# A change to a kernel

A Trainium2 kernel in raw Bass. Each change is traced through the code before it is run; then its result is given, and at the end why.

## The inputs

From the reference program:

~~~python
D_MODEL = 1024
BATCH = 1
SEQ = 1024
DEPTH = 2
GRID_W = 64
CTX_LEN = 256
D_MIX = 2 * D_MODEL
SSD_HEADS = 16
SSD_HEAD_DIM = 64
SSD_WIDTH = SSD_HEADS * SSD_HEAD_DIM
SSD_GROUPS = 4
SSD_HPG = SSD_HEADS // SSD_GROUPS
SSD_STATE = 128
SSD_GN = SSD_GROUPS * SSD_STATE
SSD_XBC = SSD_WIDTH + 2 * SSD_GN
SSD_DT = 2 * SSD_HEADS
SSD_CHUNK = 128
SHORT_CONV = 3
DIFF_HEADS = 4
DIFF_DIM = 64
DIFF_WIDTH = DIFF_HEADS * 2 * DIFF_DIM
DIFF_SCALE = DIFF_DIM ** -0.5
Q_BLOCK = 128
ROPE_BASE = 10000.0
ROPE_FREQS = DIFF_DIM // 4
HY_WIDTH = D_MIX - SSD_WIDTH - DIFF_WIDTH
HY_ORDER = 2
HY_BANDS = 16
HY_EMB = 1 + 2 * HY_BANDS
HY_HIDDEN = 64
HY_DECAY_FAST = 0.3
HY_DECAY_SLOW = 1.5
HY_DECAY_TARGET = 1e-2
HY_MIN_DECAY = math.log(HY_DECAY_TARGET) / HY_DECAY_SLOW
HY_MAX_DECAY = math.log(HY_DECAY_TARGET) / HY_DECAY_FAST
IN_SIZES = (SSD_WIDTH, SSD_XBC, SSD_DT, DIFF_WIDTH, DIFF_WIDTH, DIFF_WIDTH, DIFF_WIDTH, 3 * HY_WIDTH, HY_WIDTH)
N_IN = sum(IN_SIZES)
~~~

The reference program's inputs, by name, type and shape:

~~~text
x: float32 [1, 1024, 1024]
c: float32 [1, 1024]
ctx: float32 [1, 256, 1024]
c_ctx: float32 [1024]
w_ada: float32 [2, 1024, 3072]
b_ada: float32 [2, 3072]
w_in: float32 [2, 1024, 7200]
ssd_conv_w: float32 [2, 3, 2048]
ssd_conv_b: float32 [2, 2048]
ssd_dt_bias: float32 [2, 2, 16]
ssd_a_log: float32 [2, 2, 16]
ssd_d: float32 [2, 16]
ssd_norm_w: float32 [2, 1024]
diff_lambda: float32 [2, 4, 64]
hy_conv_w: float32 [2, 3, 1536]
hy_conv_b: float32 [2, 1536]
hy_w1: float32 [2, 33, 64]
hy_b1: float32 [2, 64]
hy_w2: float32 [2, 64, 64]
hy_b2: float32 [2, 64]
hy_w3: float32 [2, 64, 2048]
hy_b3: float32 [2, 2048]
hy_freq: float32 [2, 64]
hy_bias: float32 [2, 2, 512]
w_out: float32 [2, 2048, 1024]
ln_g: float32 [2, 1024]
ln_b: float32 [2, 1024]
~~~

## The kernel

This version passes the check below. Parts that the changes do not touch are left out, as marked.

~~~python
import math
from contextlib import ExitStack, contextmanager
import numpy as np
import concourse.bass as bass
from concourse import mybir
F32 = mybir.dt.float32
F32R = mybir.dt.float32r
ACT = mybir.ActivationFunctionType
ALU = mybir.AluOpType
AX = mybir.AxisListType
P = 128
D = 1024
KD = D // P
LAT, CTX = 1024, 256
T = CTX + LAT
TT = T // P
CT = CTX // P
DEPTH = 2
GRID_W = 64
HEADS, HD = 16, 64
GROUPS, HPG, NS = 4, 4, 128
AH, AD = 4, 64
HYW = 512
ORDER = 2
BANDS, EMB, HID = 16, 33, 64
D_MIX = 2048
KM = D_MIX // P
SSD_TILES = HEADS * HD // P
# ... lines 29 to 31 left out
BANK = 512
GW = 512
SIN_RANGE = 1.5 * 2.0 ** 23
Z0, XBC0, DT0, Q0, K0, V0, GD0, HP0, GH0, N_IN = 0, 1024, 3072, 3104, 3616, 4128, 4640, 5152, 6688, 7200
# ... lines 36 to 41 left out
    row, col = tok // GRID_W, tok % GRID_W
# ... lines 43 to 107 left out
def stage(nc, *names):
    with ExitStack() as ctx:
        sems = [ctx.enter_context(nc.semaphore(n)) for n in names]
        yield ctx, sems
        nums = sorted(s.num for s in sems)
        starts = [n for n in nums if n - 1 not in nums]
        for first in starts:
            last = first
            while last + 1 in nums:
                last += 1
            nc.all_engine_barrier(sems_to_clear=range(first, last + 1))
def sb(nc, ctx, name, shape, dtype=F32):
    return ctx.enter_context(nc.sbuf_tensor(name, list(shape), dtype))
def ps(nc, ctx, name, cols):
    return ctx.enter_context(nc.psum_tensor(name, [P, cols], F32))
PASSES = ((0, 0), (1, 0), (0, 1))
def halves(lo, n):
    return [(c, min(BANK, n - c)) for c in range(lo, n, BANK)]
def norm_stage(nc, tag, u_hi, u_lo, ident, src_lat, src_ctx, c, c_ctx, w_ada, b_ada, mod_dram):
    NCH = 3 * D // GW
    with stage(nc, tag + "c_in", tag + "wada0", tag + "wada1", tag + "bada", tag + "cond_ready",
# ... lines 129 to 144 left out
        pT = ps(nc, ctx, tag + "pT", BANK)
        px = ps(nc, ctx, tag + "px", 4 * BANK)
        batches = [list(range(CT)), list(range(CT, CT + 4)), list(range(CT + 4, TT))]
        with nc.Block() as block:
# ... lines 149 to 166 left out
            def _(act):
# ... lines 168 to 174 left out
                for b in batches:
                    for k in range(KD):
                        act.wait_ge(xT_ready, n + 1)
                        w = len(b) * P
                        scale = modT[:, KD + k, (b[0] >= CT):(b[0] >= CT) + 1]
# ... lines 180 to 248 left out
def repeat(engine, times, body):
    if times == 1:
        body(0)
    else:
        with engine.Fori(0, times) as turn:
            body(turn)
def project_stage(nc, tag, u_hi, u_lo, w_in, runs, convs, swap, cos_d, sin_d):
# ... lines 256 to 269 stand in the diff
        taps = sb(nc, ctx, tag + "taps", [P, 4, n_taps])
        cos = sb(nc, ctx, tag + "cos", [P, LAT])
        sin = sb(nc, ctx, tag + "sin", [P, LAT])
        acc = ps(nc, ctx, tag + "acc", 6 * BANK)
        sw = ps(nc, ctx, tag + "sw", 2 * BANK)
        STG_LAT = CTX + 2
        plan, base, shaped, silus = [], 0, 0, 0
        for kind, col, groups, t0, dst, crow in runs:
            plan.append((kind, col, groups, t0, dst, crow, base, shaped, silus))
# ... lines 279 to 282 left out
        with nc.Block() as block:
            @block.sync
            def _(sp):
# ... lines 286 to 289 left out
                def load_tables():
                    sp.dma_start(cos[:], cos_d).then_inc(tables_in, 16)
                    sp.dma_start(sin[:], sin_d).then_inc(tables_in, 16)
                    with nc.allow_non_contiguous_dma(reason="conv taps onto the partitions"):
                        at = 0
# ... lines 295 to 322 left out
            def _(pe):
                pe.sem_inc(acc_ready, 2)
                for kind, col, groups, t0, dst, crow, base, shaped, silus in plan:
                    def group(g):
                        for i in range(4):
# ... lines 328 to 336 left out
                            mm.then_inc(acc_ready, 1)
                            if kind == "rope":
                                pe.wait_ge(acc_free, base + 4 * g + i + 3)
                                if shaped or i:
                                    pe.wait_ge(finished, shaped + 4 * g + i)
                                for c, w in halves(0, LAT):
                                    mm = pe.matmul(sw[:, c:c + w], swap[:, :], stg[:, STG_LAT + c:STG_LAT + c + w], start=True, stop=True)
                                mm.then_inc(swapped, 1)
                    repeat(pe, groups, group)
# ... lines 346 to 353 stand in the diff
                            act.wait_ge(acc_ready, base + 4 * g + i + 3)
                            act.wait_ge(stored[s], 16 * (base // 2 + 2 * g + i // 2 + 1))
                            if kind == "gate":
                                act.activation(fin[:, s, t0:T], acc[:, a:a + T - t0], ACT.Silu).then_inc(acc_free, 1)
                                act.wait_ge(acc_free, base + 4 * g + i + 3)
                            else:
                                if kind == "rope" and t0 == 0:
                                    act.activation(fin[:, s, 0:CTX], acc[:, a:a + CTX], ACT.Copy, scale=gain).then_inc(ctx_copied, 1)
                                elif t0 == 0:
# ... lines 363 to 368 stand in the diff
                            act.dma_start(dst[bass.ds(P * (4 * g + i), P), t0:T], fin[:, s, t0:T]).then_inc(stored[s], 16)
                    repeat(act, groups, group)
                for s in range(2):
                    act.wait_ge(stored[s], 16 * (n_tiles // 2 + 1))
            @block.vector
            def _(dve):
                dve.memset(zero[:], 0.0)
                dve.memset(stg[:], 0.0).then_inc(pad_ready, 1)
                dve.wait_ge(pad_ready, 1)
                dve.wait_ge(tables_in, 64 * len(convs) + 32)
                steps = 0
                for kind, col, groups, t0, dst, crow, base, shaped, silus in plan:
                    if kind == "gate":
                        continue
                    def group(g):
                        first = steps
                        for i in range(4):
                            s, n = i % 2, 2 * (4 * g + i)
                            dve.wait_ge(acc_free, base + 4 * g + i + 3)
                            if kind == "rope":
                                dve.tensor_tensor(fin[:, s, CTX:T], stg[:, STG_LAT:STG_LAT + LAT], cos[:], ALU.mult).then_inc(conv_step, 1)
                                dve.wait_ge(swapped, shaped + 4 * g + i + 1)
# ... lines 391 to 396 stand in the diff
                            def tap(j):
                                return taps[:, j, bass.ds(tile, 1)]
                            dve.tensor_scalar(cv[:, lo:], stg[:, lo + 1:T + 2], tap(1), tap(3), ALU.mult, ALU.add).then_inc(conv_step, 1)
                            dve.wait_ge(conv_step, first + n + 1)
                            dve.scalar_tensor_tensor(cv[:, lo:], stg[:, lo:T + 1], tap(0), cv[:, lo:], ALU.mult, ALU.add).then_inc(conv_step, 1)
                            dve.wait_ge(conv_step, first + n + 2)
                            if t0 == 0:
                                dve.scalar_tensor_tensor(fin[:, s, 0:CTX], stg[:, 2:2 + CTX], tap(2), cv[:, 0:CTX], ALU.mult, ALU.add)
                            dve.scalar_tensor_tensor(fin[:, s, CTX:T], stg[:, STG_LAT + 1:STG_LAT + 1 + LAT], tap(2), cv[:, CTX + 1:], ALU.mult, ALU.add).then_inc(finished, 1)
                    repeat(dve, groups, group)
                    steps += 8 * groups
def v_dt_stage(nc, tag, u_hi, u_lo, w_in, tri, ident, dt_bias, a_log, v_d, la_d, small):
    la, dt, to_end, whole = (small[:, i] for i in range(4))
    H2 = 2 * HEADS
    with stage(nc, tag + "wv_in", tag + "wdt_in", tag + "wdt_split", tag + "wv_rounded", tag + "wv_split", tag + "vec_in", tag + "v_mm", tag + "v_copied", tag + "v_out", tag + "dt_mm",
# ... lines 412 to 419 left out
        bias = sb(nc, ctx, tag + "bias", [P, H2])
# ... lines 421 to 427 left out
        N = TT * H2
        flat = "p t h -> p (t h)"
        lam = pl[:, 0:N].rearrange("p (t h) -> p t h", h=H2)
        end = pl[:, BANK:BANK + N].rearrange("p (t h) -> p t h", h=H2)
        with nc.Block() as block:
# ... lines 433 to 494 left out
            def _(dve):
# ... lines 496 to 516 left out
                dve.tensor_copy(la, lam).then_inc(la_ready, 1)
                dve.wait_ge(la_ready, 1)
                dve.tensor_tensor(to_end, end, la, ALU.subtract).then_inc(dve_step, 1)
                dve.wait_ge(laT_mm, 1)
                dve.tensor_copy(laT[:], pt[0:H2, 0:T]).then_inc(laT_ready, 1)
                dve.wait_ge(act_step, 5)
                dve.tensor_tensor(to_end.rearrange(flat), to_end.rearrange(flat), dt.rearrange(flat), ALU.mult).then_inc(dve_step, 1)
# ... lines 524 to 557 stand in the diff
        cst = sb(nc, ctx, tag + "cst", [P, 2])
# ... lines 559 to 683 stand in the diff
                dve.tensor_tensor(lt[:], lv[:, 0:4:2], lv[:, 1:4:2], ALU.mult).then_inc(lam_step, 1)
                dve.wait_ge(lam_step, 2)
                dve.tensor_reduce(lam[:, 0:2], lt[:], AX.X, ALU.add).then_inc(lam_step, 1)
                dve.wait_ge(lam_exp, 1)
                dve.tensor_tensor(lam[:, 1:2], lam[:, 3:4], lam[:, 2:3], ALU.subtract).then_inc(lam_step, 1)
# ... lines 689 to 729 stand in the diff
    BODY = 2
    outs = list(range(first_tile, TT))
    NO = len(outs)
    order = [list(range(TT)), list(range(CT))[::-1] + list(range(CT, TT))[::-1]]
    NSTEP = TT - 1
    with stage(nc, tag + "in0", tag + "in1", tag + "z0_in", tag + "z1_in", tag + "la0_in", tag + "la1_in", tag + "skip_in", tag + "zeroed", tag + "picked", tag + "turned", tag + "x_copied",
               tag + "end_scaled", tag + "dt_scaled", tag + "state_mm", tag + "decayed", tag + "state_ready", tag + "cb_mm", tag + "cb_masked", tag + "seg_ready",
               tag + "dec_ready", tag + "w_ready", tag + "c_scaled", tag + "y_mm", tag + "skipped", tag + "gated", tag + "stored0", tag + "stored1") as (ctx, sems):
        (in0, in1, z0_in, z1_in, la0_in, la1_in, skip_in, zeroed, picked, turned, x_copied, end_scaled, dt_scaled, state_mm, decayed, state_ready, cb_mm, cb_masked, seg_ready,
         dec_ready, w_ready, c_scaled, y_mm, skipped, gated, stored0, stored1) = sems
        group_in, z_in, la_in, stored = (in0, in1), (z0_in, z1_in), (la0_in, la1_in), (stored0, stored1)
# ... lines 741 to 744 left out
        o_s = sb(nc, ctx, tag + "o", [P, BODY, XT, T])
# ... lines 746 to 756 left out
        part = sb(nc, ctx, tag + "part", [P, XT, P])
        pT = ps(nc, ctx, tag + "pT", 2 * BANK)
        pS = ps(nc, ctx, tag + "pS", 2 * BANK)
        pC = ps(nc, ctx, tag + "pC", 2 * BANK)
        pY = ps(nc, ctx, tag + "pY", 2 * BANK)
        steps = [(d, order[d][n], order[d][n + 1]) for n in range(NSTEP) for d in range(2)]
        needed = list(dict.fromkeys(c for _, c, _ in steps))
        def turns(engine, body):
            with engine.Fori(0, GROUPS // BODY) as turn:
                def groups():
                    for hh in range(BODY):
                        body(hh, BODY * turn + hh, turn)
                groups()
        with nc.Block() as block:
            @block.sync
            def _(sp):
# ... lines 773 to 775 left out
                def load_group(gr):
# ... lines 777 to 779 left out
                    t0 = first_tile * P
# ... lines 781 to 784 left out
                def store_group(gr):
                    hh, t0 = gr % BODY, first_tile * P
# ... lines 787 to 806 left out
            def _(pe):
                pe.wait_ge(zeroed, 1)
                def body(hh, gr, turn):
                    pe.wait_ge(group_in[hh], 48 * (turn + 1))
                    for p, c in enumerate(needed):
                        pe.wait_ge(x_copied, TT * gr + p + 1)
                        b = (p % 2) * BANK
                        cols = slice(c * P, (c + 1) * P)
                        for n in range(XT):
                            pe.transpose(pT[:, b + n * P:b + (n + 1) * P], xT[:, hh, n, cols], ident[:, :])
                        pe.transpose(pT[:, b + XG:b + XG + P], bT[:, hh, cols], ident[:, :]).then_inc(turned, 1)
                    for n, (d, c, nxt) in enumerate(steps):
                        pe.wait_ge(end_scaled, TT * gr + needed.index(c) + 1)
                        pe.wait_ge(state_ready, 2 * NSTEP * gr + n + 1)
                        pe.matmul(pS[:, d * BANK:d * BANK + XG], tok[:, c, XG:XG + P], xend[:, c, d].rearrange("p h e -> p (h e)"),
                                  start=True, stop=True).then_inc(state_mm, 1)
                    def outputs(i):
                        c, b = outs[i], (i % 2) * BANK
                        if i == 0:
                            pe.wait_ge(state_ready, 2 * NSTEP * (gr + 1) + 2)
                        pe.wait_ge(dt_scaled, NO * gr + i + 1)
                        pe.wait_ge(w_ready, NO * gr + i + 1)
                        pe.wait_ge(c_scaled, NO * gr + i + 1)
                        pe.wait_ge(gated, NO * gr + i + 1)
                        for j in range(HPG):
                            out = pY[HD * (j % 2):HD * (j % 2 + 1), b + (j // 2) * P:b + (j // 2 + 1) * P]
                            for d in range(2):
                                pe.matmul(out, xdt[:, c, d, j], seg[:, i % 2, d, j], start=(d == 0), stop=False)
                                mm = pe.matmul(out, state[:, d, c, j], cs[:, i % 2, d * HPG + j], start=False, stop=(d == 1))
                        mm.then_inc(y_mm, 1)
                    for i in range(NO + 1):
                        if i < NO:
                            c = outs[i]
                            pe.wait_ge(cb_masked, NO * gr + i + 1)
                            pe.matmul(pC[:, (i % 2) * BANK:(i % 2) * BANK + P], bT[:, hh, c * P:(c + 1) * P], cT[:, hh, c * P:(c + 1) * P],
                                      start=True, stop=True).then_inc(cb_mm, 1)
                        if i >= 1:
                            outputs(i - 1)
# ... lines 845 to 849 left out
                def body(hh, gr, turn):
                    for p, c in enumerate(needed):
                        act.wait_ge(turned, TT * gr + p + 1)
                        act.activation(tok[:, c], pT[:, (p % 2) * BANK:(p % 2) * BANK + XG + P], ACT.Copy).then_inc(x_copied, 1)
                    for i in range(NO):
                        act.wait_ge(seg_ready, NO * gr + i + 1)
                        act.activation(seg[:, i % 2].rearrange("p d h l -> p (d h l)"), seg[:, i % 2].rearrange("p d h l -> p (d h l)"), ACT.Exp).then_inc(dec_ready, 1)
                        act.activation(cs[:, i % 2].rearrange("p h l -> p (h l)"), la_b[:, i % 2].rearrange("p d h l -> p (d h l)"), ACT.Exp).then_inc(dec_ready, 1)
# ... lines 858 to 860 left out
                def body(hh, gr, turn):
                    pool.wait_ge(picked, gr + 1)
                    def scale(dst, kind, c):
                        x = tok[:, c, 0:XG].rearrange("p (h e) -> p h e", h=HPG).unsqueeze(1).to_broadcast([P, 2, HPG, HD])
                        return pool.tensor_tensor(dst[:, c], x, mine[:, hh, kind, c].unsqueeze(3).to_broadcast([P, 2, HPG, HD]), ALU.mult)
                    for p, c in enumerate(needed):
                        pool.wait_ge(x_copied, TT * gr + p + 3)
                        scale(xend, 2, c).then_inc(end_scaled, 1)
                    for c in outs:
                        scale(xdt, 1, c).then_inc(dt_scaled, 1)
                    for i in range(NO):
                        c = outs[i]
                        pool.wait_ge(dec_ready, 2 * (NO * gr + i) + 2)
                        pool.tensor_tensor(cs[:, i % 2], cs[:, i % 2],
                                           cT[:, hh, c * P:(c + 1) * P].unsqueeze(1).to_broadcast([P, 2 * HPG, P]), ALU.mult).then_inc(c_scaled, 1)
# ... lines 876 to 914 left out
                    def gate(i):
                        at, c = NO * gr + i, outs[i]
                        cols, b = slice(c * P, (c + 1) * P), (i % 2) * BANK
                        dve.wait_ge(y_mm, at + 3)
                        dve.wait_ge(gated, at + 2)
                        if i == 0:
                            dve.wait_ge(z_in[hh], 16 * (turn + 1))
                        for n in range(XT):
                            last = dve.scalar_tensor_tensor(part[:, n], xT[:, hh, n, cols], d_s[:, bass.ds(XT * gr + n, 1)], pY[:, b + n * P:b + (n + 1) * P], ALU.mult, ALU.add)
                        last.then_inc(skipped, 1)
                        dve.wait_ge(skipped, at + 1)
                        dve.tensor_tensor(o_s[:, hh, :, cols], part[:], zT[:, hh, :, cols], ALU.mult).then_inc(gated, 1)
# ... lines 927 to 938 left out
        self.engine, self.sem, self.n = engine, sem, 0
# ... lines 940 to 945 left out
    def scale(self, out, a, s):
        self.engine.tensor_scalar(out, a, s, None, ALU.mult).then_inc(self.sem, 1)
        self.n += 1
# ... lines 949 to 1019 left out
    for at, k in ((0, 1), (4, 3), (10, 2)):
# ... lines 1021 to 1086 left out
        sq = sb(nc, ctx, tag + "sq", [P, 2, 2, HYW])
        acc = sb(nc, ctx, tag + "acc", [P, HYW])
        rs = sb(nc, ctx, tag + "rs", [P, HYW])
        bias = sb(nc, ctx, tag + "bias", [P, ORDER, HYW])
# ... lines 1091 to 1095 left out
        cst = sb(nc, ctx, tag + "cst", [P, 1])
# ... lines 1097 to 1413 left out
def output_stage(nc, tag, first_tile, tri, o_d, w_out, norm_w, mod_d, ln_g, ln_b, h_lat, h_ctx, dst_lat, dst_ctx):
    tiles = list(range(first_tile, TT))
    NT = len(tiles)
    with stage(nc, tag + "w0_in", tag + "w1_in", tag + "w2_in", tag + "nw_in", tag + "vec_in", tag + "o_in", tag + "h_in", tag + "w_rounded", tag + "w_split", tag + "o_rounded", tag + "o_split", tag + "squared",
# ... lines 1418 to 1421 left out
        stored = (stored0, stored1)
# ... lines 1423 to 1432 left out
        sq = sb(nc, ctx, tag + "sq", [P, SSD_TILES, P])
        gate = sb(nc, ctx, tag + "gate", [P, 2, D])
# ... lines 1435 to 1440 left out
        with nc.Block() as block:
# ... lines 1442 to 1495 left out
            def _(act):
# ... lines 1497 to 1499 left out
                def store(i):
                    t = tiles[i]
                    dst = dst_ctx[t * P:(t + 1) * P] if t < CT else dst_lat[(t - CT) * P:(t - CT + 1) * P]
                    act.wait_ge(done, i + 1)
                    act.dma_start(dst, r[:, i % 2]).then_inc(stored[i % 2], 16)
                def square(i):
                    act.wait_ge(o_in, 16 * (i + 1))
                    if i:
                        act.wait_ge(sq_mm, i)
                    act.activation(sq[:], oT[:, 0:SSD_TILES], ACT.Square).then_inc(squared, 1)
                    if i >= 2:
                        act.wait_ge(out_mm, 2 * (i - 1))
                    act.activation(o_hi[:, i % 2], oT[:], ACT.Copy).then_inc(o_rounded, 1)
# ... lines 1513 to 1582 left out
def hybrid_backbone(nc, a, out):
    def dram(name, shape):
        return nc.dram_tensor(name, list(shape), F32, kind="Internal").ap()
    h_d = dram("h_d", [T, D])
# ... lines 1587 to 1593 stand in the diff
    gate_h = dram("gate_h", [512, T])
    la_d = dram("la_d", [2 * HEADS, T])
    o_d = dram("o_d", [D_MIX, T])
    KF = {J: dram("kf%d_d" % J, [ORDER, P, 2 * J + 1, HYW]) for J in (CT, LAT // P)}
    with ExitStack() as ctx:
        ident = sb(nc, ctx, "ident", [P, P])
        swap = sb(nc, ctx, "swap", [P, P])
        tri = sb(nc, ctx, "tri", [P, 3, P])
# ... lines 1602 to 1610 left out
        for layer in range(DEPTH):
            need_ctx = layer < DEPTH - 1
            t0 = 0 if need_ctx else CTX
            g = "l%d_" % layer
            h_lat, h_ctx = (a["x"][0], a["ctx"][0]) if layer == 0 else (h_d[CTX:T], h_d[0:CTX])
            with ExitStack() as uctx:
                u_hi = sb(nc, uctx, g + "u_hi", [P, KD, T], F32R)
                u_lo = sb(nc, uctx, g + "u_lo", [P, KD, T], F32R)
# ... lines 1619 to 1625 stand in the diff
                              swap, a["c_cos"], a["c_sin"])
            attention_stage(nc, g + "at_", layer, t0 // P, ident, tri, a["diff_lambda"][layer], qk_d, v_d, gate_d, o_d)
            ssd_stage(nc, g + "sd_", t0 // P, tri, ident, small, a["ssd_d"][layer], xbc_d, la_d, gate_z, o_d)
            for J, name, tok0, cols in ((LAT // P, "lat", CTX, slice(CTX, T)), (CT, "ctx", 0, slice(0, CTX))):
                if J == CT and not need_ctx:
                    continue
                first = tok0 // P
                filter_stage(nc, g + name + "f_", J, tri, a["c_feat"][:, cols], a["c_decay"][:, first:first + J], a["c_fwd_" + name],
# ... lines 1634 to 1636 left out
            dst = h_d[CTX:T] if need_ctx else out[0]
# ... lines 1638 to 1653 left out
~~~

## The check

Each version is built for the chip and then run in the instruction-level simulator with its race detector on. The run must end, and the outputs must be finite and agree with the reference within bounds. A version can fail by a data race, a semaphore race, a deadlock, NaN or inf, wrong values, a read of memory that it has not written, or a refusal by the build. The simulator fills memory that was never written with NaN and refuses most reads of bytes that still belong to an earlier tile.

## Change 1, to the kernel above

~~~diff
--- before.py
+++ after.py
@@ -256,14 +256,15 @@
     HW = GW // 2
     n_taps = sum(bias.shape[0] // P for _, bias in convs)
     with stage(nc, tag + "w0_in", tag + "w1_in", tag + "tables_in", tag + "w_rounded", tag + "w_split", tag + "pad_ready", tag + "acc_ready", tag + "acc_free",
-               tag + "swapped", tag + "conv_step", tag + "finished", tag + "silu_done", tag + "ctx_copied",
+               tag + "swapped", tag + "conv_step", tag + "finished", tag + "silu_done", tag + "ctx_copied", tag + "qk_rounded", tag + "qk_split",
                tag + "stored0", tag + "stored1") as (ctx, sems):
-        w0_in, w1_in, tables_in, w_rounded, w_split, pad_ready, acc_ready, acc_free, swapped, conv_step, finished, silu_done, ctx_copied, stored0, stored1 = sems
+        w0_in, w1_in, tables_in, w_rounded, w_split, pad_ready, acc_ready, acc_free, swapped, conv_step, finished, silu_done, ctx_copied, qk_rounded, qk_split, stored0, stored1 = sems
         w_in_sem, stored = (w0_in, w1_in), (stored0, stored1)
         wt = sb(nc, ctx, tag + "wt", [P, 2, KD, HW])
         w_hi = sb(nc, ctx, tag + "w_hi", [P, 2, KD, HW], F32R)
         w_lo = sb(nc, ctx, tag + "w_lo", [P, 2, KD, HW], F32R)
         fin = sb(nc, ctx, tag + "fin", [P, 2, T])
+        parts = sb(nc, ctx, tag + "parts", [P, 2, T], F32R)
         stg = sb(nc, ctx, tag + "stg", [P, T + 3])
         cv = sb(nc, ctx, tag + "cv", [P, T + 1])
         zero = sb(nc, ctx, tag + "zero", [P, 1])
@@ -346,8 +347,12 @@
             @block.scalar
             def _(act):
                 act.wait_ge(pad_ready, 1)
+                ctx_first = None
                 for kind, col, groups, t0, dst, crow, base, shaped, silus in plan:
                     gain = SCALE if col == Q0 else 1.0
+                    n_roped = shaped if ctx_first is None else ctx_first
+                    if kind == "rope" and t0 == 0 and ctx_first is None:
+                        ctx_first = shaped
                     def group(g):
                         for i in range(4):
                             s, a = i % 2, (i % 2) * 3 * BANK
@@ -363,6 +368,16 @@
                                     act.activation(stg[:, 1:1 + CTX], acc[:, a:a + CTX], ACT.Copy).then_inc(ctx_copied, 1)
                                 act.activation(stg[:, STG_LAT:STG_LAT + LAT], acc[:, a + CTX - t0:a + T - t0], ACT.Copy, scale=gain).then_inc(acc_free, 1)
                                 act.wait_ge(finished, shaped + 4 * g + i + 1)
+                                if kind == "rope":
+                                    n = shaped + 4 * g + i
+                                    if t0 == 0:
+                                        act.wait_ge(ctx_copied, n + 1 - n_roped)
+                                    if n:
+                                        act.wait_ge(stored[1 - s], 16 * ((n - 1) // 2 + 2))
+                                    act.activation(parts[:, 0, t0:T], fin[:, s, t0:T], ACT.Copy).then_inc(qk_rounded, 1)
+                                    act.wait_ge(qk_split, n + 1)
+                                    act.dma_start(dst[:, P * i:P * (i + 1), t0:T].rearrange("a p t -> p a t"), parts[:, :, t0:T].bitcast(F32)).then_inc(stored[s], 16)
+                                    continue
                                 if kind == "conv_silu":
                                     act.activation(fin[:, s, t0:T], fin[:, s, t0:T], ACT.Silu).then_inc(silu_done, 1)
                                     act.wait_ge(silu_done, silus + 4 * g + i + 1)
@@ -391,6 +406,8 @@
                                 dve.tensor_tensor(cv[:, 0:LAT], sw[:, 0:LAT], sin[:], ALU.mult).then_inc(conv_step, 1)
                                 dve.wait_ge(conv_step, first + n + 2)
                                 dve.tensor_tensor(fin[:, s, CTX:T], fin[:, s, CTX:T], cv[:, 0:LAT], ALU.add).then_inc(finished, 1)
+                                dve.wait_ge(qk_rounded, shaped + 4 * g + i + 1)
+                                dve.tensor_tensor(parts[:, 1, t0:T], fin[:, s, t0:T], parts[:, 0, t0:T], ALU.subtract).then_inc(qk_split, 1)
                                 continue
                             lo = 0 if t0 == 0 else CTX + 1
                             tile = crow + 4 * g + i
@@ -524,34 +541,39 @@
 def attention_stage(nc, tag, layer, first_tile, ident, tri, lam_vecs, qk_d, v_d, gate_d, o_d):
     tiles = list(range(first_tile, TT))
     nq = len(tiles)
-    BODY = 2
-    units = [(hh, q) for hh in range(BODY) for q in tiles]
+    t0 = first_tile * P
+    units = [(h, q) for h in range(AH) for q in tiles]
     NU = len(units)
     def keys(q):
         return CTX if q < CT else T
     batches = [-(-keys(q) // BANK) for _, q in units]
     before = [sum(batches[:n]) for n in range(NU + 1)]
-    with stage(nc, tag + "lam_in", tag + "in0", tag + "in1", tag + "lam_step", tag + "lam_exp", tag + "scored", tag + "maxed", tag + "exped",
-               tag + "mix_step", tag + "mixed", tag + "turned", tag + "turned_copied", tag + "pv_done", tag + "squared", tag + "sq_summed",
-               tag + "log_done", tag + "rms_ready", tag + "scaled", tag + "gated", tag + "stored0", tag + "stored1") as (ctx, sems):
-        (lam_in, in0, in1, lam_step, lam_exp, scored, maxed, exped, mix_step, mixed, turned, turned_copied, pv_done, squared, sq_summed,
-         log_done, rms_ready, scaled, gated, stored0, stored1) = sems
+    with stage(nc, tag + "lam_in", tag + "s00_in", tag + "s01_in", tag + "s10_in", tag + "s11_in", tag + "v0_in", tag + "v1_in",
+               tag + "lam_step", tag + "lam_exp", tag + "scored", tag + "maxed", tag + "exped", tag + "mix_step", tag + "mixed", tag + "turned",
+               tag + "turned_copied", tag + "pv_done", tag + "squared", tag + "log_done", tag + "rms_ready", tag + "scaled", tag + "o_turned",
+               tag + "gated", tag + "stored0", tag + "stored1") as (ctx, sems):
+        (lam_in, s00_in, s01_in, s10_in, s11_in, v0_in, v1_in, lam_step, lam_exp, scored, maxed, exped, mix_step, mixed, turned, turned_copied,
+         pv_done, squared, log_done, rms_ready, scaled, o_turned, gated, stored0, stored1) = sems
         stored = (stored0, stored1)
-        head_in = (in0, in1)
-        q_s = sb(nc, ctx, tag + "q", [P, BODY, T])
-        k_s = sb(nc, ctx, tag + "k", [P, BODY, T])
-        g_s = sb(nc, ctx, tag + "g", [P, BODY, T])
-        v_s = sb(nc, ctx, tag + "v", [P, BODY, TT, P])
-        o_s = sb(nc, ctx, tag + "o", [P, BODY, T])
+        score_in = ((s00_in, s01_in), (s10_in, s11_in))
+        value_in = (v0_in, v1_in)
+        q_s = sb(nc, ctx, tag + "q", [P, 2, 2, T], F32R)
+        k_hi = sb(nc, ctx, tag + "k_hi", [P, 2, 2, T], F32R)
+        k_lo = sb(nc, ctx, tag + "k_lo", [P, 2, 2, T], F32R)
+        g_s = sb(nc, ctx, tag + "g", [P, 2, T])
+        v_s = sb(nc, ctx, tag + "v", [P, 2, TT, P])
+        o_s = sb(nc, ctx, tag + "o", [P, 2, T])
         prob = sb(nc, ctx, tag + "prob", [P, 2, 2, T])
         mix = sb(nc, ctx, tag + "mix", [P, 2, T])
         mixT = sb(nc, ctx, tag + "mixT", [P, TT, P])
-        sq = sb(nc, ctx, tag + "sq", [P, 2, P])
-        rms = sb(nc, ctx, tag + "rms", [P, 2, P])
-        part = sb(nc, ctx, tag + "part", [P, P])
+        junk = sb(nc, ctx, tag + "junk", [P, P])
+        o_t = sb(nc, ctx, tag + "o_t", [P, 2, P])
         nmax = sb(nc, ctx, tag + "nmax", [P, 2, 2])
         sums = sb(nc, ctx, tag + "sums", [P, 2, 2])
-        recip = sb(nc, ctx, tag + "recip", [P, 2, 2])
+        recip = sb(nc, ctx, tag + "recip", [P, 4, 2])
+        back = sb(nc, ctx, tag + "back", [P, 2])
+        ss = sb(nc, ctx, tag + "ss", [P, 2])
+        rms = sb(nc, ctx, tag + "rms", [P, 2, 2])
         lv = sb(nc, ctx, tag + "lv", [P, 4, AD])
         lt = sb(nc, ctx, tag + "lt", [P, 2, AD])
         lam = sb(nc, ctx, tag + "lam", [P, 4])
@@ -559,125 +581,133 @@
         pS = ps(nc, ctx, tag + "pS", 6 * BANK)
         pT = ps(nc, ctx, tag + "pT", BANK)
         pO = ps(nc, ctx, tag + "pO", BANK)
-        def turns(engine, body):
-            with engine.Fori(0, AH // BODY) as turn:
-                body(turn)
         with nc.Block() as block:
             @block.sync
             def _(sp):
                 sp.dma_start(lv[:], lam_vecs.partition_broadcast(P)).then_inc(lam_in, 16)
-                t0 = first_tile * P
+                def load(h):
+                    s, row = h % 2, P * h
+                    if h >= 2:
+                        sp.wait_ge(gated, (h - 1) * nq)
+                    for m in range(2):
+                        lo = row + AD * m
+                        for part in range(2):
+                            at = slice(AD * part, AD * (part + 1))
+                            sp.dma_start(q_s[at, s, m, t0:].bitcast(F32), qk_d[part, lo:lo + AD, t0:]).then_inc(score_in[s][m], 16)
+                            sp.dma_start(k_hi[at, s, m].bitcast(F32), qk_d[0, HYW + lo:HYW + lo + AD]).then_inc(score_in[s][m], 16)
+                            sp.dma_start(k_lo[at, s, m].bitcast(F32), qk_d[1, HYW + lo:HYW + lo + AD]).then_inc(score_in[s][m], 16)
+                    sp.dma_start(v_s[:, s], v_d.rearrange("(t p) n -> p t n", p=P)[:, :, row:row + P]).then_inc(value_in[s], 16)
+                    sp.dma_start(g_s[:, s, t0:], gate_d[row:row + P, t0:]).then_inc(value_in[s], 16)
                 def store(h):
-                    sp.wait_ge(gated, (h + 1) * nq + 1)
-                    sp.dma_start(o_d[1024 + h * P:1024 + (h + 1) * P, t0:], o_s[:, h % BODY, t0:]).then_inc(stored[h % BODY], 16)
+                    sp.wait_ge(gated, (h + 1) * nq)
+                    sp.dma_start(o_d[1024 + h * P:1024 + (h + 1) * P, t0:], o_s[:, h % 2, t0:]).then_inc(stored[h % 2], 16)
+                load(0)
+                load(1)
                 for h in range(AH):
-                    hh, row = h % BODY, P * h
-                    if h >= BODY:
-                        store(h - BODY)
-                        sp.wait_ge(stored[hh], 16 * (h // BODY))
-                    sp.dma_start(q_s[:, hh, t0:], qk_d[row:row + P, t0:]).then_inc(head_in[hh], 16)
-                    sp.dma_start(k_s[:, hh], qk_d[row + HYW:row + HYW + P, :]).then_inc(head_in[hh], 16)
-                    sp.dma_start(v_s[:, hh], v_d.rearrange("(t p) n -> p t n", p=P)[:, :, row:row + P]).then_inc(head_in[hh], 16)
-                    sp.dma_start(g_s[:, hh, t0:], gate_d[row:row + P, t0:]).then_inc(head_in[hh], 16)
-                for h in range(AH - BODY, AH):
                     store(h)
-                for hh in range(BODY):
-                    sp.wait_ge(stored[hh], 16 * (AH // BODY))
+                    if h + 2 < AH:
+                        load(h + 2)
+                for s in range(2):
+                    sp.wait_ge(stored[s], 16 * (AH // 2))
             @block.tensor
             def _(pe):
-                pe.wait_ge(lam_exp, 1)
-                def body(g):
-                    def scores(n, m):
-                        hh, q = units[n]
-                        if q == tiles[0] and m == 0:
-                            pe.wait_ge(head_in[hh], 64 * (g + 1))
-                        pe.wait_ge(exped, 2 * (NU * g + n) + m + 1)
-                        for c, w in halves(0, keys(q)):
-                            mm = pe.matmul(pS[:, m * 3 * BANK + c:m * 3 * BANK + c + w], q_s[AD * m:AD * (m + 1), hh, q * P:(q + 1) * P],
-                                           k_s[AD * m:AD * (m + 1), hh, c:c + w], start=True, stop=True)
-                        mm.then_inc(scored, 1)
-                    def turn(n, b):
-                        hh, q = units[n]
-                        if b == 0:
-                            pe.wait_ge(mixed, NU * g + n + 3)
-                        pe.wait_ge(turned_copied, before[NU] * g + before[n] + b + 1)
-                        for kt in range(4 * b, min(4 * b + 4, keys(q) // P)):
-                            mm = pe.transpose(pT[:, (kt % 4) * P:(kt % 4 + 1) * P], mix[:, n % 2, kt * P:(kt + 1) * P], ident[:, :])
-                        mm.then_inc(turned, 1)
-                    def values(n):
-                        hh, q = units[n]
-                        pe.wait_ge(scaled, NU * g + n + 1)
-                        for kt in range(keys(q) // P):
-                            if kt % 4 == 0:
-                                pe.wait_ge(turned_copied, before[NU] * g + before[n] + kt // 4 + 2)
-                            mm = pe.matmul(pO[:, 0:P], v_s[:, hh, kt], mixT[:, kt], start=(kt == 0), stop=(kt == keys(q) // P - 1))
-                        mm.then_inc(pv_done, 1)
-                    def squares(n):
-                        pe.wait_ge(squared, NU * g + n + 1)
-                        pe.matmul(pO[:, P:2 * P], tri[:, 2], sq[:, n % 2], start=True, stop=True).then_inc(sq_summed, 1)
-                    for i in range(NU + 3):
-                        turning = batches[i - 2] if 2 <= i < NU + 2 else 0
-                        if turning:
-                            turn(i - 2, 0)
-                        if i < NU:
-                            scores(i, 0)
-                        if i >= 3:
-                            squares(i - 3)
-                        if turning > 1:
-                            turn(i - 2, 1)
-                        if i < NU:
-                            scores(i, 1)
-                        if turning > 2:
-                            turn(i - 2, 2)
-                        if turning:
-                            values(i - 2)
-                turns(pe, body)
+                def scores(n, m):
+                    h, q = units[n]
+                    s = h % 2
+                    if q == tiles[0]:
+                        pe.wait_ge(score_in[s][m], 96 * (h // 2 + 1))
+                    if n:
+                        pe.wait_ge(exped, 2 * (n - 1) + m + 1)
+                    for c, w in halves(0, keys(q)):
+                        out = pS[:, m * 3 * BANK + c:m * 3 * BANK + c + w]
+                        pe.matmul(out, q_s[:, s, m, q * P:(q + 1) * P], k_hi[:, s, m, c:c + w], start=True, stop=False)
+                        mm = pe.matmul(out, q_s[:, s, m, q * P:(q + 1) * P], k_lo[:, s, m, c:c + w], start=False, stop=True)
+                    mm.then_inc(scored, 1)
+                def turn(n, b):
+                    h, q = units[n]
+                    if b == 0:
+                        pe.wait_ge(mixed, n + 1)
+                    if n or b:
+                        pe.wait_ge(turned_copied, before[n] + b)
+                    if b == 0 and n >= 3:
+                        pe.wait_ge(gated, n - 2)
+                    for kt in range(4 * b, min(4 * b + 4, keys(q) // P)):
+                        mm = pe.transpose(pT[:, (kt % 4) * P:(kt % 4 + 1) * P], mix[:, n % 2, kt * P:(kt + 1) * P], ident[:, :])
+                    mm.then_inc(turned, 1)
+                def turn_out(n, alone):
+                    pe.wait_ge(scaled, n + 1)
+                    if alone:
+                        pe.wait_ge(turned_copied, before[NU])
+                        if n:
+                            pe.wait_ge(gated, n)
+                    pe.transpose(pT[:, 2 * P:3 * P], o_t[:, n % 2], ident[:, :]).then_inc(o_turned, 1)
+                def values(n):
+                    h, q = units[n]
+                    if q == tiles[0]:
+                        pe.wait_ge(value_in[h % 2], 32 * (h // 2 + 1))
+                    if n:
+                        pe.wait_ge(scaled, n)
+                    for kt in range(keys(q) // P):
+                        if kt % 4 == 0:
+                            pe.wait_ge(turned_copied, before[n] + kt // 4 + 1)
+                        mm = pe.matmul(pO[:, 0:P], mixT[:, kt], v_s[:, h % 2, kt], start=(kt == 0), stop=(kt == keys(q) // P - 1))
+                    mm.then_inc(pv_done, 1)
+                for i in range(NU + 4):
+                    turning = batches[i - 2] if 2 <= i < NU + 2 else 0
+                    if turning > 1:
+                        turn(i - 2, 0)
+                    if i < NU:
+                        scores(i, 0)
+                    if turning > 2:
+                        turn(i - 2, 1)
+                    if i < NU:
+                        scores(i, 1)
+                    if turning:
+                        turn(i - 2, turning - 1)
+                    if 4 <= i:
+                        turn_out(i - 4, not turning)
+                    if turning:
+                        values(i - 2)
             @block.scalar
             def _(act):
                 act.preload_act_table_set("natural_log_exp_and_others")
-                act.sem_inc(exped, 2)
-                act.sem_inc(turned_copied, 1)
                 act.wait_ge(lam_step, 3)
                 act.activation(lam[:, 2:4], lam[:, 0:2], ACT.Exp).then_inc(lam_exp, 1)
-                def body(g):
-                    def exp(n, m):
-                        hh, q = units[n]
-                        act.wait_ge(maxed, 2 * (NU * g + n) + m + 1)
-                        act.wait_ge(mixed, NU * g + n + 1)
-                        act.activation(prob[:, n % 2, m, 0:keys(q)], pS[:, m * 3 * BANK:m * 3 * BANK + keys(q)], ACT.Exp,
-                                       bias=nmax[:, n % 2, m:m + 1], accum_out=sums[:, n % 2, m:m + 1]).then_inc(exped, 1)
-                    def turn(n, b):
-                        hh, q = units[n]
-                        act.wait_ge(turned, before[NU] * g + before[n] + b + 1)
-                        w = min(BANK, keys(q) - b * BANK)
-                        act.activation(mixT[:, 4 * b:4 * b + w // P].rearrange("p a b -> p (a b)"), pT[:, 0:w], ACT.Copy).then_inc(turned_copied, 1)
-                    def square(n):
-                        act.wait_ge(pv_done, NU * g + n + 1)
-                        act.activation(sq[:, n % 2], pO[:, 0:P], ACT.Square).then_inc(squared, 1)
-                    def norm(n):
-                        act.wait_ge(sq_summed, NU * g + n + 1)
-                        act.activation(rms[:, n % 2], pO[:, P:2 * P], ACT.Ln, scale=1.0 / P, bias=cst[:, 0:1]).then_inc(log_done, 1)
-                        act.wait_ge(log_done, NU * g + n + 1)
-                        act.activation(rms[:, n % 2], rms[:, n % 2], ACT.Exp, scale=-0.5, bias=cst[:, 1:2]).then_inc(rms_ready, 1)
-                    for i in range(NU + 3):
-                        turning = batches[i - 2] if 2 <= i < NU + 2 else 0
-                        for b in range(min(turning, 2)):
-                            turn(i - 2, b)
-                        if i >= 3:
-                            norm(i - 3)
-                        if i < NU:
-                            exp(i, 0)
-                        if turning > 2:
-                            turn(i - 2, 2)
-                        if i < NU:
-                            exp(i, 1)
-                        if turning:
-                            square(i - 2)
-                turns(act, body)
+                def exp(n, m):
+                    h, q = units[n]
+                    act.wait_ge(maxed, 2 * n + m + 1)
+                    if n >= 2:
+                        act.wait_ge(mixed, n - 1)
+                    act.activation(prob[:, n % 2, m, 0:keys(q)], pS[:, m * 3 * BANK:m * 3 * BANK + keys(q)], ACT.Exp,
+                                   bias=nmax[:, n % 2, m:m + 1], accum_out=sums[:, n % 2, m:m + 1]).then_inc(exped, 1)
+                def copy(n, b):
+                    h, q = units[n]
+                    act.wait_ge(turned, before[n] + b + 1)
+                    w = min(BANK, keys(q) - b * BANK)
+                    act.activation(mixT[:, 4 * b:4 * b + w // P].rearrange("p a b -> p (a b)"), pT[:, 0:w], ACT.Copy).then_inc(turned_copied, 1)
+                def norm(n):
+                    act.wait_ge(pv_done, n + 1)
+                    act.activation(junk[:], pO[:, 0:P], ACT.Square, scale=recip[:, n % 4, 0:1], accum_out=ss[:, n % 2:n % 2 + 1]).then_inc(squared, 1)
+                    act.wait_ge(squared, n + 1)
+                    act.activation(rms[:, n % 2, 0:1], ss[:, n % 2:n % 2 + 1], ACT.Ln, scale=1.0 / P, bias=cst[:, 0:1]).then_inc(log_done, 1)
+                    act.wait_ge(log_done, n + 1)
+                    act.activation(rms[:, n % 2, 1:2], rms[:, n % 2, 0:1], ACT.Exp, scale=-0.5, bias=cst[:, 1:2]).then_inc(rms_ready, 1)
+                for i in range(NU + 3):
+                    turning = batches[i - 2] if 2 <= i < NU + 2 else 0
+                    if turning > 1:
+                        copy(i - 2, 0)
+                    if i >= 3:
+                        norm(i - 3)
+                    if turning > 2:
+                        copy(i - 2, 1)
+                    if i < NU:
+                        exp(i, 0)
+                    if turning:
+                        copy(i - 2, turning - 1)
+                    if i < NU:
+                        exp(i, 1)
             @block.vector
             def _(dve):
-                dve.sem_inc(scaled, 1)
-                dve.sem_inc(mixed, 2)
                 dve.memset(cst[:, 0:1], RMS_EPS)
                 dve.memset(cst[:, 1:2], math.log(1.0 - lam_init(layer))).then_inc(lam_step, 1)
                 dve.wait_ge(lam_in, 16)
@@ -689,41 +719,44 @@
                 dve.wait_ge(lam_step, 4)
                 dve.tensor_scalar(lam[:, 0:1], lam[:, 1:2], -lam_init(layer), None, ALU.add).then_inc(lam_step, 1)
                 dve.wait_ge(lam_step, 5)
-                def body(g):
-                    def maximum(n, m):
-                        hh, q = units[n]
-                        dve.wait_ge(scored, 2 * (NU * g + n) + m + 1)
-                        dve.tensor_reduce(nmax[:, n % 2, m:m + 1], pS[:, m * 3 * BANK:m * 3 * BANK + keys(q)], AX.X, ALU.max, negate=True).then_inc(maxed, 1)
-                    def combine(n):
-                        hh, q = units[n]
-                        s, steps = n % 2, 3 * (NU * g + n)
-                        dve.wait_ge(exped, 2 * (NU * g + n) + 4)
-                        dve.reciprocal(recip[:, s], sums[:, s]).then_inc(mix_step, 1)
-                        dve.wait_ge(mix_step, steps + 1)
-                        dve.tensor_scalar(recip[:, s, 1:2], recip[:, s, 1:2], lam[:, 0:1], None, ALU.mult).then_inc(mix_step, 1)
-                        if n >= 2:
-                            dve.wait_ge(turned, before[NU] * g + before[n - 1])
-                        dve.tensor_scalar(mix[:, s, 0:keys(q)], prob[:, s, 0, 0:keys(q)], recip[:, s, 0:1], None, ALU.mult).then_inc(mix_step, 1)
-                        dve.wait_ge(mix_step, steps + 3)
-                        dve.scalar_tensor_tensor(mix[:, s, 0:keys(q)], prob[:, s, 1, 0:keys(q)], recip[:, s, 1:2], mix[:, s, 0:keys(q)], ALU.mult, ALU.add).then_inc(mixed, 1)
-                    def gate(n):
-                        hh, q = units[n]
-                        dve.wait_ge(rms_ready, NU * g + n + 1)
-                        dve.wait_ge(gated, NU * g + n + 1)
-                        dve.tensor_tensor(part[:], pO[:, 0:P], rms[:, n % 2], ALU.mult).then_inc(scaled, 1)
-                        dve.wait_ge(scaled, NU * g + n + 2)
-                        dve.tensor_tensor(o_s[:, hh, q * P:(q + 1) * P], part[:], g_s[:, hh, q * P:(q + 1) * P], ALU.mult).then_inc(gated, 1)
-                    for i in range(NU + 3):
-                        if i < NU:
-                            maximum(i, 0)
-                        if 1 <= i < NU + 1:
-                            combine(i - 1)
-                        if i >= 3:
-                            gate(i - 3)
-                        if i < NU:
-                            maximum(i, 1)
-                dve.sem_inc(gated, 1)
-                turns(dve, body)
+                def maximum(n, m):
+                    h, q = units[n]
+                    dve.wait_ge(scored, 2 * n + m + 1)
+                    dve.tensor_reduce(nmax[:, n % 2, m:m + 1], pS[:, m * 3 * BANK:m * 3 * BANK + keys(q)], AX.X, ALU.max, negate=True).then_inc(maxed, 1)
+                def combine(n):
+                    h, q = units[n]
+                    s = n % 2
+                    dve.wait_ge(exped, 2 * n + 2)
+                    dve.reciprocal(recip[:, n % 4], sums[:, s]).then_inc(mix_step, 1)
+                    dve.wait_ge(mix_step, 2 * n + 1)
+                    dve.tensor_scalar(back[:, s:s + 1], recip[:, n % 4, 1:2], sums[:, s, 0:1], lam[:, 0:1], ALU.mult, ALU.mult).then_inc(mix_step, 1)
+                    dve.wait_ge(mix_step, 2 * n + 2)
+                    if n >= 2:
+                        dve.wait_ge(turned, before[n - 1])
+                    dve.scalar_tensor_tensor(mix[:, s, 0:keys(q)], prob[:, s, 1, 0:keys(q)], back[:, s:s + 1], prob[:, s, 0, 0:keys(q)], ALU.mult, ALU.add).then_inc(mixed, 1)
+                def scale(n):
+                    dve.wait_ge(rms_ready, n + 1)
+                    if n >= 2:
+                        dve.wait_ge(o_turned, n - 1)
+                    dve.tensor_scalar(o_t[:, n % 2], pO[:, 0:P], recip[:, n % 4, 0:1], rms[:, n % 2, 1:2], ALU.mult, ALU.mult).then_inc(scaled, 1)
+                def gate(n):
+                    h, q = units[n]
+                    dve.wait_ge(o_turned, n + 1)
+                    dve.wait_ge(turned_copied, before[min(n + 2, NU - 1) + 1])
+                    if q == tiles[0] and h >= 2:
+                        dve.wait_ge(stored[h % 2], 16 * (h // 2))
+                    dve.tensor_tensor(o_s[:, h % 2, q * P:(q + 1) * P], pT[:, 2 * P:3 * P], g_s[:, h % 2, q * P:(q + 1) * P], ALU.mult).then_inc(gated, 1)
+                for i in range(NU + 4):
+                    if i < NU:
+                        maximum(i, 0)
+                    if 1 <= i < NU + 1:
+                        combine(i - 1)
+                    if 3 <= i < NU + 3:
+                        scale(i - 3)
+                    if i < NU:
+                        maximum(i, 1)
+                    if i >= 4:
+                        gate(i - 4)
 def ssd_stage(nc, tag, first_tile, tri, ident, small, skip, xbc_d, la_d, gate_z, o_d):
     XG = HPG * HD
     XT = XG // P
@@ -1587,7 +1620,7 @@
     mod_d = dram("mod_d", [2, D])
     gate_z = dram("gate_z", [1024, T])
     xbc_d = dram("xbc_d", [2048, T])
-    qk_d = dram("qk_d", [1024, T])
+    qk_d = dram("qk_d", [2, 1024, T])
     v_d = dram("v_d", [T, HYW])
     gate_d = dram("gate_d", [512, T])
     hp_d = dram("hp_d", [1536, T])
@@ -1619,7 +1652,7 @@
                 norm_stage(nc, g + "n_", u_hi, u_lo, ident, h_lat, h_ctx, a["c"], a["c_ctx"], a["w_ada"][layer], a["b_ada"][layer], mod_d)
                 v_dt_stage(nc, g + "v_", u_hi, u_lo, a["w_in"][layer], tri, ident, a["ssd_dt_bias"][layer], a["ssd_a_log"][layer], v_d, la_d, small)
                 project_stage(nc, g + "p_", u_hi, u_lo, a["w_in"][layer],
-                              [("rope", Q0, 1, t0, qk_d[0:512], None), ("rope", K0, 1, 0, qk_d[512:1024], None),
+                              [("rope", Q0, 1, t0, qk_d[:, 0:512], None), ("rope", K0, 1, 0, qk_d[:, 512:1024], None),
                                ("gate", GD0, 1, t0, gate_d, None), ("gate", Z0, 2, t0, gate_z, None), ("gate", GH0, 1, t0, gate_h, None),
                                ("conv_silu", XBC0, 4, 0, xbc_d, 0), ("conv", HP0, 3, t0, hp_d, a["ssd_conv_b"].shape[1] // P)],
                               [(a["ssd_conv_w"][layer], a["ssd_conv_b"][layer]), (a["hy_conv_w"][layer], a["hy_conv_b"][layer])],
~~~

### Trace

1. Hunks in order.
- project_stage: new semaphores qk_rounded, qk_split; new tile `parts` [P,2,T] F32R.
- ACT: `n_roped`/`ctx_first`; rope tiles are copied to parts[:,0] and stored from `parts` on stored[s].
- DVE: parts[:,1] = fin − parts[:,0].
- attention_stage: unrolled over AH heads; q_s, k_hi, k_lo [P,2,2,T] F32R; junk, o_t, back, ss, rms, recip [P,4,2]; new semaphores; the output transpose goes to pT[:, 256:384].
- qk_d becomes [2,1024,T], and the calls are sliced to match.

2. ctx_copied count. Layer 0 (t0=0): the Q run has shaped=0, n_roped=0, ctx_first=0, so it waits 1..4. The K run has shaped=4, n_roped=0 and waits 5..8, with one increment per tile. Layer 1: Q has t0=CTX, so no copy and no wait. K has n_roped=4 and waits n+1−4 = 1..4. Both match.

3. Reuse of `parts`. The existing wait `stored[s], 16*(base//2+2g+i//2+1)` is 16 for tile 0, and the final wait is 16*(n_tiles//2+1). Both imply a starting credit of 16; the line giving it is left out. For n=1 the new wait is stored[0] ≥ 32, the credit plus tile 0's store. n=2: stored[1] ≥ 32, tile 1's. n=7: stored[0] ≥ 80, the credit plus tiles 0,2,4,6. The previous DMA has landed before parts[:,0] is rewritten. DVE writes parts[:,1] after `qk_rounded ≥ n+1`, which follows that wait. One DMA is in flight per semaphore, and each tile still adds 16.

4. fin hazards. ACT reads fin after `finished`. ACT writes fin[:, s, 0:CTX] for tile n+2 after its `qk_split ≥ n+1` wait. DVE rewrites fin[:, s, CTX:T] after `acc_free` of tile n+2, which ACT raises after that same wait. Ordered.

5. Loads. score_in[s][m] takes 2 parts × 3 DMAs × 16 = 96 per head, and PE waits 96·(h//2+1). value_in takes 32 and PE waits 32·(h//2+1). load(h+2) waits `gated ≥ (h+1)*nq`, after every score, value and gate of head h. In layer 0 (nq=10), scores(20,0) at PE step 20 needs gate(9) at DVE step 13, so there is no cycle. q_s columns t0: are written and q ≥ first_tile is read. DVE reads g_s after o_turned(n) ← scaled(n) ← rms_ready ← pv_done ← values(n), which waited on value_in.

6. Arithmetic. Partitions 0:64 of q_s hold q_hi and 64:128 hold q_lo, with k duplicated on both, so the two matmuls sum (q_hi+q_lo)·(k_hi+k_lo). `back` = lam·sum0/sum1, mix = p0 + back·p1, and recip0 is applied in `scale` and inside the Square. Ln with scale 1/P over 128 free columns matches the old mean. Chunks are 512, 512 and 256 columns in separate banks, each group with its own `start=True`.

7. pS, prob, sums. scores(n,m) waits `exped ≥ 2(n−1)+m+1`, exp(n−1,m) done. exp(n,m) waits `mixed ≥ n−1`, so combine(n−2) has finished with prob and sums. maximum(n,m) rewrites nmax after scored, which implies exp(n−1,m), hence exp(n−2,m). recip[n%4] is rewritten by combine(n+4) at DVE step n+5, after scale(n) at step n+3 waited rms_ready. DVE then passes `exped ≥ 2(n+4)+2`, which needs scored(n+4,1). PE reaches it at step n+4, after values(n+1) at step n+3 waited `scaled ≥ n+1`. Closed by that wait.

8. pO. values(n) waits `scaled ≥ n`; norm waits pv_done; scale waits rms_ready. The three engines take the bank in turn. mixT: copy(n,0) follows turn(n,0), and matmuls complete in program order (the Trainium skill, TensorE: Matmul & The Clock Gate), so values(n−1) has finished reading.

9. pT is `ps(..., BANK)`, a single 2 KiB bank. PE step i ends with `turn(i-2, turning-1)`, then `turn_out(i-4, not turning)`, then values. The last batch is kt 8,9 for T keys or kt 0,1 for CTX keys, so columns 0:256. It increments `turned`, which releases ACT's `copy(i-2, turning-1)` reading `pT[:, 0:w]` with w=256. Is turn_out's write to `pT[:, 2*P:3*P]` ordered with that read?
- turn_out waits `scaled ≥ n+1`, and waits turned_copied only `if alone`.
- At i=4 in layer 0, unit 2 has q=2, three batches, and before = [0,1,2,5]. PE waits turned_copied ≥ 4 for turn(2,2), so copy(2,1) is done. turned reaches 5, and turn_out(0, False) waits scaled ≥ 1.
- scale(0) ran at DVE step 3, and values(1) at PE step 3 already waited `scaled ≥ 1`, so the wait holds at once.
- ACT order at step 4: copy(2,0), norm(1), copy(2,1), exp(4,0), copy(2,2). copy(2,2) waits `turned ≥ 5` and nothing on o_turned.
- turn_out(0) does not wait for turned_copied ≥ 5; that wait appears only later, in values(2) at kt=8.

So a PE write of columns 256:384 and an ACT read of columns 0:256 are unordered, on all 128 partitions of one bank. The Trainium skill, PSUM — Partial Sum Buffer, states that two engines on one bank and quadrant collide even at disjoint columns, and that guards must go by bank. The same pair recurs at every step i=4..NU+1, 38 times in layer 0.

10. Other pT pairs. gate(n) waits `turned_copied ≥ before[min(n+2,NU-1)+1]`; for n=0 that is 5, so the DVE read follows copy(2,2). turn(n,0) waits `gated ≥ n−2`: turn(3,0) follows gate(0), and turn(3,1) and turn(3,2) come after it on PE. turn_out(1) follows turn(3,0) in program order. At the tail (NU=40), turn_out(38, True) waits turned_copied ≥ before[40] and gated ≥ 38. Only the pair in step 9 lacks a guard.

11. Deadlock? At step i, PE's turn(i−2,0) needs gate(i−5), from DVE step i−1. gate(i−4) needs turn_out(i−4) and copy(i−2,last). ACT reaches that copy after exp(i,0), which needs maximum(i,0), first in DVE step i. scale(i−3) needs norm(i−3), which needs values(i−3) from PE step i−1. Every wait points backwards.

12. Space per partition. q_s, k_hi, k_lo and prob take 20480 B each (81920). g_s, v_s, o_s and mix take 10240 B each (40960). mixT takes 5120 B, and the small tiles about 3.5 KiB. The total is near 129 KiB against about 208 KiB usable; attention_stage is called outside the u_hi block. PSUM uses 6+1+1 = 8 banks.

13. Operand legality. The DMAs bitcast the F32R tiles to F32, so no cast is asked of SP or ACT. Both scalars in `scale` are fp32 pointers with one PSUM tensor input, and gate has one PSUM input. Whether the build accepts an F32R matmul operand filled through an F32 view, the Trainium skill does not say; this stays an open risk of refusal.

14. Weighing. Counts, reuse and arithmetic close. The unordered same-bank pair in step 9 is structural, present on every schedule from step 4 of layer 0's attention. A build refusal would come earlier but is only possible. The forecast is a PSUM bank conflict on pT between turn_out's transpose and ACT's last copy; a pass would need the detector to track bytes rather than banks.

Verdict before the run: it fails with a data race (chance of passing: 36 in 100).

### Result

The version failed with a data race.

~~~text
PsumBankConflict: PSUM bank conflict (core 0): Activation READ(l0_at_pT) and the earlier PE WRITE(l0_at_pT) both use PSUM bank 6, partitions 0-31, and nothing orders them: the earlier instruction is PE instruction #4460 and engine Activation is only synchronized with PE instructions through #4459.
Prior Instruction I-4666 :  PE Matmult wait:S[l0_at_scaled]>=1 out=[dt.float32@l0_at_pT_set+256:[[512, 128], [1, 128]]] in=[dt.float32@ident_set:[[128, 128], [1, 128]], dt.float32@l0_at_o_t_set:[[256, 128], [1, 128]]] start_tensor_calc=True stop_tensor_calc=True is_transpose=True tile_size=(128, 128) tile_position=(0, 0)  update:S[l0_at_o_turned]++1
Current Instruction I-6216 : ACT Activation wait:S[l0_at_turned]>=5 out=[dt.float32@l0_at_mixT_set+1024:[[1280, 128], [1, 256]]] in=[dt.float32@l0_at_pT_set:[[512, 128], [1, 256]], 0, 1, 0] func=ActivationFunctionType.Copy  update:S[l0_at_turned_copied]++1
~~~

## Trying a fix

Step 9 found it: the PE write waiting `l0_at_scaled` >= 1 is `turn_out(0, False)`, and the ACT read waiting `l0_at_turned` >= 5 is `copy(2, 2)`. Outside the tail, `turn_out` must also wait for unit n+2's last copy, `before[n+3]`, capped at NU.

~~~diff
--- before.py
+++ after.py
@@ -637,8 +637,7 @@
                 def turn_out(n, alone):
                     pe.wait_ge(scaled, n + 1)
-                    if alone:
-                        pe.wait_ge(turned_copied, before[NU])
-                        if n:
-                            pe.wait_ge(gated, n)
+                    pe.wait_ge(turned_copied, before[min(n + 3, NU)])
+                    if alone and n:
+                        pe.wait_ge(gated, n)
                     pe.transpose(pT[:, 2 * P:3 * P], o_t[:, n % 2], ident[:, :]).then_inc(o_turned, 1)
                 def values(n):
~~~

For unit 0 the new wait is `turned_copied` >= 5, so `copy(2, 2)` ends before the transpose. That copy needs only `turned` from the transposes just issued and earlier work, so no cycle arises; in the tail the count stays `before[NU]`. Other bank users already hand over through `gated`, `turned` or `scaled`. The remaining risk is a fault in later units, in layer 1 or in the values, which the early stop hid. Chance of passing: 86 in 100.

The patched version passed the check.

The run confirms step 9: with `turn_out` waiting for `before[min(n + 3, NU)]`, both layers pass, so no later fault was hidden; it was not run on a chip. On `pT` itself the other hand-overs are `turned`, `turned_copied`, `o_turned` and `gated`; `scaled` hands over `pO`. The patch cures the fault. It gives up the overlap of ACT's last copy with `turn_out` and the first matmuls of `values`. Calling `turn_out` after `values(i - 2)`, which already waits for that copy, would also order the pair; no run tested this.

## Why change 1 failed

The rule is in the message and in the Trainium skill, PSUM — Partial Sum Buffer: two engines must not touch one bank and quadrant at once, even at disjoint columns. That page reports error 1004 and mostly wrong reads, so a chip would be harmed where the two overlap.

Before the change, PE never wrote `pT` after raising `turned` until `turned_copied` allowed it.

The trace in hindsight. Steps 9 and 10 decided it: step 9 named the pair, and step 10 found the other users of `pT` guarded. The count of 38 in step 9 holds (i=4..41, NU=40).

Step 3 inferred the starting credit of 16 on `stored` from left-out lines, and step 12's total omitted the tiles that live outside the stage (`ident`, `swap`, `tri`, and any declared in left-out lines). The patched version leaves those lines alone and passes, so neither did harm. The doubt of step 13 is settled for this kernel: the build accepted these F32R operands, filled through an F32 view by DMAs from the Internal `qk_d`. The message settles the doubt of step 14: the detector reports a shared bank and partitions although the columns are disjoint.

To carry over. When a change adds a PE write into spare columns of a PSUM bank that another engine reads, check whether it stands before or after the instruction whose semaphore releases that reader. If after, either it needs a wait that implies the reader's completion or the reader needs one that implies the write's, since disjoint columns of one bank and quadrant still collide. If before, it must still be ordered after the bank's previous reader. The same care is due for any two of TensorE, ScalarE and VectorE on one bank and quadrant, two reads included.
